# A change to a kernel

A Trainium2 kernel in Tile. Each change is traced through the code before it is run; then its result is given, and at the end why.

## The inputs

From the reference program:

~~~python
D_MODEL = 1024
BATCH = 1
SEQ = 256
DEPTH = 2
CHUNK = 64
N_A_LAYERS = max(1, DEPTH // 2)
N_B_LAYERS = DEPTH - N_A_LAYERS
GLA_HEADS = 4
GLA_DK = D_MODEL // 2 // GLA_HEADS
GLA_DV = D_MODEL // GLA_HEADS
GLA_GATE_RANK = 16
GLA_GATE_TAU = 16.0
GLA_HK = GLA_HEADS * GLA_DK
GLA_HV = GLA_HEADS * GLA_DV
GLA_IN = 2 * GLA_HK + 2 * GLA_HV + GLA_GATE_RANK
DIFF_HEADS = 8
DIFF_DH = D_MODEL // (2 * DIFF_HEADS)
DIFF_DV = 2 * DIFF_DH
DIFF_QK = DIFF_HEADS * DIFF_DH
Q_BLOCK = 128
REL_BUCKETS = 32
REL_MAX_DIST = 128
MOE_GROUPS = 4
MOE_EXPERTS_PER_GROUP = 4
MOE_EXPERTS = MOE_GROUPS * MOE_EXPERTS_PER_GROUP
MOE_TOPK = 2
MOE_FF = D_MODEL // 2
DEEPNORM_ALPHA = (2.0 * DEPTH) ** 0.25
DEEPNORM_BETA = (8.0 * DEPTH) ** -0.25
LN_EPS = 1e-5
NEG_INF = -1e30
kernel_name = 'hybrid_gla_diffattn_hmoe_yoco'
_drawn_inputs = setup_inputs
def setup_inputs(seed: int = 0) -> dict:
    key = jax.random.key(seed)
    ks = jax.random.split(key, 24)
    def nrm(k, shape, scale):
        return jax.random.normal(k, shape, jnp.float32) * scale
    D = D_MODEL
    return {
        'x': nrm(ks[0], (BATCH, SEQ, D), 1.0),
        'a_w_in': nrm(ks[1], (N_A_LAYERS, D, GLA_IN), D ** -0.5),
        'a_w_gate2': nrm(ks[2], (N_A_LAYERS, GLA_GATE_RANK, GLA_HK), GLA_GATE_RANK ** -0.5),
        'a_b_gate': nrm(ks[3], (N_A_LAYERS, GLA_HK), 0.1),
        'a_g_norm': 1.0 + nrm(ks[4], (N_A_LAYERS, GLA_HV), 0.02),
        'a_w_out': nrm(ks[5], (N_A_LAYERS, GLA_HV, D), GLA_HV ** -0.5 * DEEPNORM_BETA),
        'kv_w': nrm(ks[6], (D, 2 * DIFF_QK + DIFF_HEADS * DIFF_DV), D ** -0.5),
        'b_w_q': nrm(ks[7], (N_B_LAYERS, D, 2 * DIFF_QK), D ** -0.5),
        'b_lam_q1': nrm(ks[8], (N_B_LAYERS, DIFF_DH), 0.1),
        'b_lam_k1': nrm(ks[9], (N_B_LAYERS, DIFF_DH), 0.1),
        'b_lam_q2': nrm(ks[10], (N_B_LAYERS, DIFF_DH), 0.1),
        'b_lam_k2': nrm(ks[11], (N_B_LAYERS, DIFF_DH), 0.1),
        'b_g_sub': 1.0 + nrm(ks[12], (N_B_LAYERS, DIFF_DV), 0.02),
        'b_w_out': nrm(ks[13], (N_B_LAYERS, DIFF_HEADS * DIFF_DV, D), (DIFF_HEADS * DIFF_DV) ** -0.5 * DEEPNORM_BETA),
        'rel_table': nrm(ks[14], (REL_BUCKETS, DIFF_HEADS), 0.2),
        'moe_w_group': nrm(ks[15], (DEPTH, D, MOE_GROUPS), D ** -0.5),
        'moe_b_group': nrm(ks[16], (DEPTH, MOE_GROUPS), 0.01),
        'moe_w_router': nrm(ks[17], (DEPTH, D, MOE_EXPERTS), D ** -0.5),
        'moe_b_router': nrm(ks[18], (DEPTH, MOE_GROUPS, MOE_EXPERTS_PER_GROUP), 0.01),
        'moe_w_gate': nrm(ks[19], (DEPTH, MOE_EXPERTS, D, MOE_FF), D ** -0.5),
        'moe_w_up': nrm(ks[20], (DEPTH, MOE_EXPERTS, D, MOE_FF), D ** -0.5),
        'moe_w_down': nrm(ks[21], (DEPTH, MOE_EXPERTS, MOE_FF, D), MOE_FF ** -0.5 * DEEPNORM_BETA),
        'ln_g': 1.0 + nrm(ks[22], (DEPTH, 2, D), 0.02),
        'ln_b': nrm(ks[23], (DEPTH, 2, D), 0.02),
    }
def setup_inputs(seed=0):
    import zlib
    import numpy as np
    out = dict(_drawn_inputs(seed))
    spreads = {}
    factors = {'a_b_gate': 4.601,
     'a_g_norm': 7.799,
     'b_lam_k1': 8.0,
     'b_lam_q2': 8.0,
     'b_g_sub': 8.0,
     'moe_b_group': 7.457,
     'moe_b_router': 7.872}
    for name, (base, spread) in spreads.items():
        noise = np.random.default_rng([zlib.crc32(name.encode()), seed]).standard_normal(out[name].shape)
        drawn = base * np.exp(spread * noise) if base else spread * noise
        out[name] = jnp.asarray(drawn.astype(out[name].dtype))
    for name, factor in factors.items():
        out[name] = (out[name] * factor).astype(out[name].dtype)
    return out
~~~

## The kernel

This version passes the check below. Parts that the changes do not touch are left out, as marked.

~~~python
import contextlib
import math
import numpy as np
import concourse.bass as bass
import concourse.tile as tile
from concourse import mybir
from concourse._compat import with_exitstack
F32 = mybir.dt.float32
F32R = mybir.dt.float32r
I32 = mybir.dt.int32
AF = mybir.ActivationFunctionType
ALU = mybir.AluOpType
# ... lines 13 to 15 left out
D = 1024
S = 256
KC = D // 128
E = 16
FF = 512
ALPHA = math.sqrt(2.0)
# ... lines 22 to 29 left out
NPB = 73 + 512
R_BR, R_LAM, R_BG = 0, 40, 296
@with_exitstack
def body(ctx, tc, x, w_in, wa_out, kv_w, wq, wb_out, wg, wu, wd, gate2, rows, rtab, lng, lnb, cblob, pblob, onehot, out):
    nc = tc.nc
    pe, act, dve, pool, sp = nc.tensor, nc.scalar, nc.vector, nc.gpsimd, nc.sync
    const = ctx.enter_context(tc.tile_pool(name="const", bufs=1))
    ringp = ctx.enter_context(tc.tile_pool(name="ring", bufs=RING))
    spare = ctx.enter_context(tc.tile_pool(name="spare", bufs=1))
    small = ctx.enter_context(tc.tile_pool(name="small", bufs=1))
    psum = ctx.enter_context(tc.tile_pool(name="psum", bufs=1, space=PSUM))
    dram = ctx.enter_context(tc.tile_pool(name="dram", bufs=1, space=DRAM))
    uid = [0]
    def nm(s):
        uid[0] += 1
        return f"{s}{uid[0]}"
    def pA():
        return psum.tile([128, 512], F32, tag="A", bufs=4, name=nm("pA"))
    def pB():
        return psum.tile([128, 512], F32, tag="B", bufs=2, name=nm("pB"))
    def pC():
        return psum.tile([128, 512], F32, tag="C", bufs=2, name=nm("pC"))
    def sm(shape, tag, dt=F32, bufs=2):
        return small.tile(shape, dt, tag=tag, bufs=bufs, name=nm(tag))
    act.preload_act_table_set("natural_log_exp_and_others")
    cb = const.tile([128, NCB], F32, name="cb")
    xa = const.tile([128, 2, D], F32, name="xa")
# ... lines 57 to 59 left out
    ident = ident_r.bitcast(F32)
    zero_r = const.tile([128, 1], F32R, name="zero_r")
    iota = cb[:, C_IO:C_IO + 64]
    pb = const.tile([128, NPB], F32, name="pb")
# ... lines 64 to 79 left out
        for _ in range(3):
# ... lines 81 to 83 left out
    def split_w(pool_, t, k, scale=None):
        src = t[k // 4][:, k % 4]
        hi = pool_.tile([128, 512], F32R, tag="hi", bufs=3, name=nm("hi"))
        last_hi[0] = hi
        lo = pool_.tile([128, 512], F32R, tag="lo", bufs=2, name=nm("lo"))
# ... lines 89 to 95 left out
    def mm3(o, l, r, first, last, skip=False):
# ... lines 97 to 99 left out
    def proj_tok(pool_, t, xs, evac=None, scale=None):
        ps = [pA(), pA()]
        ws = []
# ... lines 103 to 117 left out
    def proj_T(pool_, t, x_, evac, side=iter(())):
        ps = [pA(), pA()]
        for k in range(KC):
# ... lines 121 to 123 left out
            for c in range(4):
                w = slice(c * 128, c * 128 + 128)
                o = ps[c // 2][:, (c % 2) * 256:(c % 2) * 256 + 256]
                mm3(o, (hi[:, w], lo[:, w]), (x_[0][:, k], x_[1][:, k]), k == 0 and c % 2 == 0, k == KC - 1, True)
        for j in range(2):
            evac(j, ps[j])
    def transposes(src, evac, kps=range(4)):
        for kp in kps:
            p = pC()
            for kk in range(2):
                k = 2 * kp + kk
                for b in range(2):
                    pe.transpose(p[:, kk * 256 + b * 128:kk * 256 + b * 128 + 128], src[:, b, k * 128:(k + 1) * 128], ident)
            evac(kp, p)
    def split_T(hl):
        def ev(kp, p):
            pv = p.rearrange("p (k t) -> p k t", k=2)
            hi, lo = hl(kp)
            act.activation(hi, pv, AF.Copy)
            dve.tensor_sub(lo, pv, hi)
        return ev
    def bcast_row(r, tile_):
        p = tile_()
# ... lines 147 to 152 left out
        act.activation(junk(), v, AF.Square, accum_out=st[1][:, b, h:h + 1])
    def norm_stats():
        return sm([128, 2, 2], "lns"), sm([128, 2, 2], "lnq")
    def norm_mean(st):
        nd = sm([128, 2], "lnm")
# ... lines 158 to 174 left out
        act.activation(y, var, AF.Abs_reciprocal_sqrt, bias=cb[:, C_EPS:C_EPS + 1])
# ... lines 176 to 180 left out
        return ringp.tile([128, 2048], F32, tag="ring", name=nm("W"))
# ... lines 182 to 196 left out
    def load_moe(layer, res):
        n, spares = 0, []
        for e in range(E):
            gu, dn = [], []
            res.append((gu, dn))
            for j in range(6):
# ... lines 203 to 213 left out
                else:
                    t = t.rearrange("p (k f) -> p k f", k=2)
                    sp.dma_start(t, wd[layer, e, (j - 4) * 256:(j - 4) * 256 + 256].rearrange("(k p) f -> p k f", p=128))
                    dn.append(t)
        yield
    def spare_tile(i, shape, dt, name):
        return spare.tile(shape, dt, tag=f"x{i}", bufs=1, name=name)
# ... lines 221 to 235 stand in the diff
        sp.dma_start(u_f, cblob[:, C_U:C_U + 128])
        sp.dma_start(lrw[:, :, 0:16], w_in[0, :, 3072:3088].rearrange("(k p) f -> p k f", p=128))
        for c in range(4):
            sp.dma_start(g2[32 * c:32 * c + 16], gate2[0])
        sp.dma_start(g2[16:17], rows[0:1, R_BG:R_BG + 512])
# ... lines 241 to 247 left out
    sp.dma_start(rt, rtab)
    sp.dma_start(pb, pblob)
    sp.dma_start(rw, rows[0:1, 0:R_LAM])
# ... lines 251 to 257 stand in the diff
    W_o0 = [load_cols([(wa_out[0], j * 512, 512)]) for j in range(2)]
    moe_loads = load_moe(0, M0)
    next(moe_loads)
# ... lines 261 to 267 stand in the diff
        next(moe_loads)
        late["T1"] = T1
        late["v"] = [load_cols([(kv_w, 1024, 512)])]
        late["p"] = [load_cols([(wq[0], h * 128, 128), (wq[0], 512 + h * 128, 128), (kv_w, h * 128, 128), (kv_w, 512 + h * 128, 128)]) for h in range(4)]
        late["v"].append(load_cols([(kv_w, 1536, 512)]))
        late["o"] = [load_cols([(wb_out[0], j * 512, 512)]) for j in range(2)]
# ... lines 274 to 280 stand in the diff
        dve.tensor_add(sel_r, ident[0:64, 0:32], ident[0:64, 32:64])
        act.activation(u_r, u_f, AF.Copy)
        act.activation(lnr, lnf, AF.Copy)
        dve.tensor_sub(lnr[32:64], lnf[32:64], lnr[32:64])
        for layer in range(2):
            i = 2 * layer
# ... lines 287 to 293 stand in the diff
                dve.tensor_reduce(r[:, j], a[:, :, 0:20].rearrange("p k e -> p e k"), op=ALU.add, axis=AX.X)
            p = pC()
            pe.matmul(p[:, 0:40], ones, r.rearrange("p j e -> p (j e)"), start=True, stop=True)
            pe.matmul(p[:, 20:40], ones[0:1, :], rw[:, R_BR + 20 * layer:R_BR + 20 * layer + 20], start=False, stop=True, skip_group_check=True)
            rb = const.tile([128, 2, 20], F32, name=f"rowb{layer}")
            dve.tensor_copy(rb, p[:, 0:40].rearrange("p (j e) -> p j e", j=2))
            wrg.append(t)
# ... lines 301 to 310 stand in the diff
        dve.tensor_reduce(ls[:, 0:2], lp, op=ALU.add, axis=AX.X)
        act.activation(ls[:, 0:2], ls[:, 0:2], AF.Exp)
        dve.tensor_sub(ls[:, 2:3], ls[:, 1:2], ls[:, 0:1])
        dve.tensor_scalar(ls[:, 3:4], ls[:, 2:3], -LAM0, None, op0=ALU.add)
        p = pB()
        pe.matmul(p[:, 0:1], ones[0:1, :], ls[:, 3:4], start=True, stop=True)
        nlam = sm([128, 1], "nlam", bufs=1)
        dve.tensor_copy(nlam, p[:, 0:1])
# ... lines 319 to 325 stand in the diff
            for i in range(2):
# ... lines 327 to 340 stand in the diff
        junk = lambda: mp.tile([128, 512], F32, tag="hi", bufs=3, name=nm("junk"))
        pl = pB()
        for h in range(2):
            ps = proj_tok(mp, slots[h], xs, scale=scale)
            if h == 1:
                act.activation(sm([128, 2], "warm"), last_hi[0][:, 0:2], AF.Abs_reciprocal_sqrt, scale=0.0, bias=1.0)
            for b in range(2):
                add_branch(st, ps[b], b, h, junk)
            for b in range(2):
# ... lines 350 to 353 left out
                xt, src = xtf(h, b), p.rearrange("p (k t) -> p k t", k=4)
# ... lines 355 to 360 left out
        nd = norm_mean(st)
        lt = mp.tile([128, S], F32, tag="hi", bufs=3, name=nm("lt"))
        dve.tensor_copy(lt, pl[:, 0:256])
        rstd = norm_rstd(st, nd)
# ... lines 365 to 369 left out
        for b in range(2):
            bs = slice(b * 20, b * 20 + 20)
            dve.scalar_tensor_tensor(lgf[:, bs], rowb[layer][:, 0], nd[:, b:b + 1], pl[:, bs], op0=ALU.mult, op1=ALU.add)
        for b in range(2):
            bs = slice(b * 20, b * 20 + 20)
            dve.scalar_tensor_tensor(lgf[:, bs], lgf[:, bs], rstd[:, b:b + 1], rowb[layer][:, 1], op0=ALU.mult, op1=ALU.add)
        return lg, rstd, nd, fold
# ... lines 377 to 384 stand in the diff
                with tc.issue_after(getattr(after, "ins", after)):
# ... lines 386 to 396 stand in the diff
            with tc.issue_after(fold.ins if hasattr(fold, "ins") else fold):
                for i in range(14):
                    zero(y[i // 2 % 2][i % 2])
            for i in range(4):
                if i:
# ... lines 402 to 412 stand in the diff
            pp = pC()
            sv = sel.rearrange("p b g e -> p b (g e)")
            pe.matmul(pp[:, 0:32], u_r, sel.rearrange("p b g e -> p (b g e)"), start=True, stop=True)
            pe.matmul(pp[:, 16:32], ones_r, sv[:, 0], start=False, stop=True, skip_group_check=True)
            pc = pB()
            pe.matmul(pc[0:1, 0:16], ones_r[:, 0:1], sv[:, 0], start=True, stop=False)
            pe.matmul(pc[0:1, 0:16], ones_r[:, 0:1], sv[:, 1], start=False, stop=True)
            cnt = sm([1, E + 1], "cnt", I32)
            dve.tensor_copy(cnt[:, 0:E], pc[0:1, 0:16])
            dve.tensor_reduce(cnt[:, E:E + 1], pc[0:1, 0:EARLY], op=ALU.max, axis=AX.X)
            posm = sm([128, 2, 16], "posm")
            dve.scalar_tensor_tensor(posm, sv, -OFF, pp[:, 0:32].rearrange("p (b e) -> p b e", b=2), op0=ALU.mult, op1=ALU.add)
            OH = {}
            def one_hot(g):
                OH[g] = mp.tile([128, 2, 4, 64], F32R, tag="OH", bufs=2, name=nm("OH"))
                for b in range(2):
                    dve.tensor_tensor(OH[g][:, b],
# ... lines 430 to 462 stand in the diff
                comb = sm([128, 2, 4, 4], "comb")
                dve.tensor_mul(comb, exv[:, :, 1:5], top)
                sg = sm([128, 2, 4], "sg")
                dve.tensor_reduce(sg, comb, op=ALU.add, axis=AX.X)
                s1 = sm([128, 2], "s1")
                dve.tensor_reduce(s1, exv[:, :, 0], op=ALU.add, axis=AX.X)
                dve.tensor_mul(sg, sg, s1.unsqueeze(2).broadcast_to([128, 2, 4]))
                dve.reciprocal(sg, sg)
                dve.tensor_mul(sg, sg, goh)
                dve.tensor_mul(comb, comb, sg.unsqueeze(3).broadcast_to([128, 2, 4, 4]))
                return comb.rearrange("p b g e -> p b (g e)")
            def s_prep(e, ohv, m, tag="st", bufs=2):
# ... lines 475 to 480 left out
                st = mp.tile([128, S], F32R, tag=tag, bufs=bufs, name=nm("st"))[0:2 * m]
                dve.tensor_scalar(st, p[0:2 * m, 0:256], 0.0, None, op0=ALU.is_gt)
                ws = sm([128, 1], "w" + tag, bufs=bufs)
                jk = mp.tile([128, S], F32, tag="jk", bufs=1, name=nm("jk"))
                act.activation(jk[0:2 * m], p[0:2 * m, 0:256], AF.Copy, accum_out=ws[0:2 * m])
                return st, ws
            def gu_part(e, js, xg, p, nt):
                m, fw = 128 // nt, FF // nt
                for j in js:
                    w = M[e][0][j]
                    for kk in range(2):
                        k = 2 * j + kk
                        for c in range(nt):
                            mm = pe.matmul(p[c * m:c * m + m, 0:2 * fw].rearrange("p (g f) -> p g f", g=2), xg(k), w[:, :, kk, c * fw:c * fw + fw],
                                           start=k == 0, stop=k == KC - 1)
                return mm
# ... lines 497 to 503 left out
            def tr_part(h, nt, filler=0):
                n = 4 // nt
                pt = pC()
                for c in range(n):
                    mm = pe.transpose(pt[:, c * 128:c * 128 + 128], h[:, c * 128:c * 128 + 128], ident)
                warm(filler, mm)
                ht = mp.tile([128, n, 128], F32, tag="ht", bufs=2, name=nm("ht"))
                dve.tensor_copy(ht, pt[:, 0:n * 128].rearrange("p (c t) -> p c t", c=n))
                return ht
            def down_part(e, ht, ws, nt, filler=0):
                m, n, w = 128 // nt, 4 // nt, D // nt
                p = [pB(), pC()]
                for q in range(4):
                    for c in range(nt):
                        mm = pe.matmul(p[2 * c // nt][c * m:c * m + m, 0:w], ht[:, q % n, (q // n) * m:(q // n) * m + m], M[e][1][q // 2][:, q % 2, c * w:c * w + w],
                                  start=q == 0, stop=q == 3)
                warm(filler, mm)
                o = [mp.tile([128, 512], F32R, tag="o", bufs=2, name=nm("o"))[0:2 * m] for _ in range(2)]
                for c in range(nt):
                    h, f = 2 * c // nt, slice(c * w % 512, c * w % 512 + w)
                    src, a = p[h][c * m:c * m + m, 0:w], h * m
                    hi, lo = o[h][a:a + m, f], o[h][m - a:2 * m - a, f]
                    act.activation(hi, src, AF.Copy, scale=ws[a:a + m, 0:1])
                    dve.scalar_tensor_tensor(lo, src, ws[a:a + m, 0:1], hi, op0=ALU.mult, op1=ALU.subtract)
                return o
            def scatter(st, o, last):
                for b in range(2):
                    for c in range(2):
                        mm = pe.matmul(y[b][c], st[:, b * 128:b * 128 + 128], o[c], start=False, stop=last, skip_group_check=True)
                return mm
            def overflow(e, base, nt):
                m, w, n = 128 // nt, D // nt, KC // nt
                oh = mp.tile([128, 2, 64], F32, tag="ohx", bufs=1, name=nm("ohx"))
                pm = sm([128, 2], "pmx", bufs=1)
                dve.tensor_scalar(pm, posm[:, :, e], -float(base), None, op0=ALU.add)
# ... lines 539 to 548 stand in the diff
                p = pC()
                for j in range(n):
                    mm = pe.transpose(p[:, j * 128:j * 128 + 128], xr[:, j * 128:j * 128 + 128], ident)
                warm(3, mm)
                xg = mp.tile([128, KC, m], F32, tag="o", bufs=2, name=nm("xgx"))
                xv = xg.rearrange("p (c j) m -> p j c m", j=n)
                gv, bv = (pb[:, c:c + KC].rearrange("p (c j) -> p j c", j=n).unsqueeze(3).broadcast_to([128, n, nt, m]) for c in (gcol, bcol))
                dve.tensor_mul(xv, p[:, 0:w].rearrange("p (j c m) -> p j c m", j=n, c=nt), gv)
                dve.tensor_add(xv, xv, bv)
                p = pB()
                warm(4, gu_part(e, range(4), lambda k: xg[:, k], p, nt))
                h = act_part(p, nt, "jk")
                st, ws = s_prep(e, lambda b: oh[:, b, 0:m], m, "sl", 1)
                warm(4, scatter(st, down_part(e, tr_part(h, nt, 2), ws, nt, 8), True))
            def general(e):
                n = nc.values_load(cnt[0:1, e:e + 1], min_val=0, max_val=S)
                with tc.If(n > 64):
                    overflow(e, 64, 4)
                    with tc.If(n > 96):
                        overflow(e, 96, 2)
                        with tc.If(n > 160):
# ... lines 570 to 588 stand in the diff
                g = e // 4
                if e % 4 == 0 and e:
                    one_hot(g)
                    gather_group(g)
                sl4 = slice((e % 4) * 64, (e % 4) * 64 + 64)
                xg = lambda k, t=xg_tiles[g], s=sl4: t[:, k, s]
                p = pB()
                gu_part(e, (0, 1), xg, p, 2)
                if prev is not None:
                    o = down_part(e - 1, tr_part(prev[0], 2), prev[2], 2)
                sp_ = s_prep(e, lambda b: OH[g][:, b, e % 4], 64)
                mm = gu_part(e, (2, 3), xg, p, 2)
                if e > 12:
                    warm(4, mm)
                if prev is not None:
                    scatter(prev[1], o, False)
                h = act_part(p, 2)
                if e >= EARLY:
# ... lines 607 to 617 stand in the diff
                            for a in (hi, lo):
                                pe.matmul(y[b][h], ident_r, a, start=False, stop=False, skip_group_check=True)
                if e == 9 and layer:
                    gb = spare_tile(0, [128, 2, 2, 512], F32, "gb")
                    for i in range(2):
                        for h in range(2):
                            act.activation(gb[:, i, h], bcast_row(8 * i + 4 * layer + 2 + h, pC), AF.Copy)
                if e == 9 and side:
                    side()
            o = down_part(E - 1, tr_part(prev[0], 2), prev[2], 2)
            act.activation(sm([128, 2], "warm"), o[0][:, 0:2], AF.Abs_reciprocal_sqrt, scale=0.0, bias=1.0)
            scatter(prev[1], o, True)
            if layer == 0:
                p = pB()
                for i in range(20):
                    zero(p)
            mv, bn = sm([128, 2, 2], "mv"), sm([128, 2, 2, 6], "bn")
            hs = [slice(0, 512), slice(512, 1024)]
            rstd = [sm([128, 1], "rstd") for _ in range(2)]
            nd = sm([128, 2], "lnm")
            junk = lambda: mp.tile([128, 512], F32, tag="o", bufs=2, name=nm("junk"))
# ... lines 639 to 660 left out
            for b in range(2):
                if layer == 0:
                    nr = sm([128, 1], "nr")
# ... lines 664 to 672 left out
            def last(b, h):
# ... lines 674 to 679 left out
    xhi = mp.tile([128, KC, S], F32R, tag="xhi", name="xThi")
    xlo = spare_tile(0, [128, KC, S], F32R, "xTlo")
# ... lines 682 to 690 left out
    xs = lambda k: (xhi[:, k], xlo[:, k])
# ... lines 692 to 695 left out
    def gate():
        pl = pB()
        for r in range(4):
# ... lines 699 to 705 stand in the diff
        for b in range(2):
            pe.matmul(pd[:, 16 + b:17 + b], lrT[:, b * 128:b * 128 + 128], cb[:, C_SUM:C_SUM + 1], start=True, stop=True)
        dve.tensor_copy(s, pd[:, 16:18])
        for b in range(2):
            pz = pB()
            pe.matmul(pz, lrT[:, b * 128:b * 128 + 128], g2, start=True, stop=True)
# ... lines 712 to 755 left out
    def head_scan(h, qT, kd, v):
        st = None
        po = pC()
        for b in range(2):
            pk = [pB(), pB()]
            for cc in range(2):
                rs = slice(cc * 64, cc * 64 + 64)
# ... lines 763 to 769 stand in the diff
                    dve.scalar_tensor_tensor(ns, st, dec[:, h, c:c + 1], pk[cc][:, 0:256], op0=ALU.mult, op1=ALU.add)
                st = ns
                pe.matmul(po[cc * 64:cc * 64 + 64, b * 256:b * 256 + 256], qT[:, c * 64:c * 64 + 64], ns, start=True, stop=True)
        act.activation(o_sb[:, :, h * 256:h * 256 + 256], po.rearrange("p (b d) -> p b d", b=2), AF.Copy)
    o_sb = None
    prev = None
    for h in range(4):
# ... lines 777 to 780 left out
        if prev is not None:
            head_scan(h - 1, *prev)
        prev = cur
        if h == 1:
            for b in range(2):
                pool.tensor_scalar(xa[:, b], xa[:, b], ALPHA, s[:, b:b + 1], op0=ALU.mult, op1=ALU.add)
    head_scan(3, *prev)
# ... lines 788 to 794 stand in the diff
    og = []
    srt = spare_tile(1, [128, 2, 2, 512], F32, "srt")
    for j in range(2):
        sr = srt[:, j]
        proj_tok(mp, W_r[j], xs, lambda b, p: act.activation(sr[:, b], p, AF.Silu))
# ... lines 800 to 807 left out
            t = mp.tile([128, 2, 4, S], F32R, tag="xhi", name="ogT1")
# ... lines 809 to 824 left out
    with tc.tile_pool(name="mix1", bufs=1) as mp:
        xhi = mp.tile([128, KC, S], F32R, tag="xhi", name="x1Thi")
        xlo = mp.tile([128, KC, S], F32R, tag="xlo", name="x1Tlo")
        def affine_T(kp, p):
            f = mp.tile([128, 2, 256], F32, tag="sc", bufs=2, name=nm("f"))
            for kk in range(2):
                k = 2 * kp + kk
                g, bb = pb[:, P_G + 8 + k:P_G + 9 + k], pb[:, P_B + 8 + k:P_B + 9 + k]
                pk = p[:, kk * 256:kk * 256 + 256]
                act.activation(xhi[:, k], pk, AF.Identity, scale=g, bias=bb)
                if kk:
                    act.activation(f[:, kk], pk, AF.Identity, scale=g, bias=bb)
                else:
                    dve.tensor_scalar(f[:, kk], pk, g, bb, op0=ALU.mult, op1=ALU.add)
            dve.tensor_sub(xlo[:, 2 * kp:2 * kp + 2], f, xhi[:, 2 * kp:2 * kp + 2])
# ... lines 840 to 858 stand in the diff
                    sc = mp.tile([128, 2, 256], F32, tag="sc", bufs=2, name=nm("sc"))
                    m_ = sm([128, 2], "mrow", bufs=4)
                    for w in range(2):
                        pe.matmul(p[:, w * 256:w * 256 + n], qk[rs, w, b * 128:b * 128 + 128], qk[rs, 2 + w, 0:n], start=True, stop=True)
                    for w in range(2):
                        dve.tensor_tensor_reduce(out=sc[:, w, 0:n], in0=p[:, w * 256:w * 256 + n], in1=T[:, h, 256 - n:256], scale=1.0, scalar=3e38,
                                                 op0=ALU.add, op1=ALU.min, accum_out=m_[:, w:w + 1])
                    for w in range(2):
                        act.activation(sc[:, w, 0:n], sc[:, w, 0:n], AF.Exp, scale=-1.0, bias=m_[:, w:w + 1], accum_out=es[:, b, h, w:w + 1])
                    c_ = sm([128, 1], "crow", bufs=4)
                    dve.reciprocal(c_, es[:, b, h, 1:2])
                    dve.scalar_tensor_tensor(c_, c_, nlam[:, 0:1], es[:, b, h, 0:1], op0=ALU.mult, op1=ALU.mult)
                    wv = wt_[:, b:2 * b + 1].rearrange("p c k -> p (c k)")
# ... lines 872 to 886 stand in the diff
                pe.matmul(o1, wt[:, 1], v[:, 0, hs], start=True, stop=False)
                pe.matmul(o1, wt[:, 2], v[:, 1, hs], start=False, stop=True)
            return po
        def pv_norm(hp, po):
            ssq = sm([128, 2, 2], "ssq1")
            fac = sm([128, 2, 2], "fac")
            r1 = sm([128, 2, 2], "r1")
            for b in range(2):
                for hh in range(2):
                    act.activation(og[:, b, hp * 256 + hh * 128:hp * 256 + hh * 128 + 128], po[:, b * 256 + hh * 128:b * 256 + hh * 128 + 128], AF.Square, accum_out=ssq[:, b, hh:hh + 1])
            dve.reciprocal(r1, es[:, :, 2 * hp:2 * hp + 2, 0])
            dve.tensor_mul(fac, r1, r1)
            dve.tensor_mul(fac, fac, ssq)
            dve.tensor_scalar(fac, fac, 1.0 / 128, EPS, op0=ALU.mult, op1=ALU.add)
            rr = newton_rsqrt(fac, [128, 2, 2], "df")
            dve.tensor_mul(rr, rr, r1)
            dve.tensor_mul(og[:, :, hp * 256:hp * 256 + 256].rearrange("p b (h d) -> p b h d", h=2), po.rearrange("p (b h d) -> p b h d", b=2, h=2),
                           rr.unsqueeze(3).broadcast_to([128, 2, 2, 128]))
        ws = []
        for hp in range(4):
# ... lines 907 to 920 stand in the diff
        xtq = mp.tile([128, 2, 4, 128], F32, tag="qk", name="xtq")
        xt1 = lambda h, b: xtq[:, b] if h else mp.tile([128, 4, 128], F32, tag="sc", bufs=2, name=nm("xts"))
        rt_ = out_norm(mp, 1, late["o"], lambda k: (ohi[:, k], olo[:, k]), lambda k: gsub[:, 0:1], xt1)
    moe(1, M1, *rt_)
def _rel_onehot():
# ... lines 926 to 928 left out
    for lo, v in ((12, 9), (16, 10), (23, 11), (32, 12), (46, 13), (64, 14), (91, 15)):
        large = np.where(n >= lo, v, large)
    bucket = np.where(rel > 0, 16, 0) + np.where(n < 8, n, large)
    oh = np.zeros((32, 384), np.float32)
    oh[bucket, np.arange(384)] = 1.0
# ... lines 934 to 948 left out
def kernel(**inputs):
# ... lines 950 to 956 left out
        np.pad(wr, ((0, 0), (0, 0), (0, 12))).reshape(2, KC, 128, 32).transpose(2, 0, 1, 3).reshape(128, 512)], axis=1)
# ... lines 958 to 969 left out
    for name, v in arrs:
        v = np.ascontiguousarray(v)
        arrays[f"in_{name}_dram"] = v
        args.append(nc.dram_tensor(f"in_{name}_dram", v.shape, mybir.dt.from_np(v.dtype), kind="ExternalInput").ap())
    args.append(nc.dram_tensor("out_0_dram", (1, S, D), F32, kind="ExternalOutput").ap())
# ... lines 975 to 978 left out
~~~

## The check

Each version is built for the chip and then run in the instruction-level simulator with its race detector on. The run must end, and the outputs must be finite and agree with the reference within bounds. A version can fail by a data race, a semaphore race, a deadlock, NaN or inf, wrong values, a read of memory that it has not written, or a refusal by the build. The simulator fills memory that was never written with NaN and refuses most reads of bytes that still belong to an earlier tile. Tile gives a tile its slot at its first write; tiles of one tag take their slots in the order in which the code first writes them, while other ready work may be reordered; a deadlock over slots is found when the kernel is built. The race detector takes semaphore waits and drains, with what follows from them, as order. Queue order serves between TensorE's matmuls and transposes, except in the row-tile case below; on another engine it does not order a compute instruction's write after an earlier compute instruction's read, whatever the distance. It also counts as data races, when nothing orders them, two engines on one PSUM bank and 32-partition quadrant, reads included; two matmuls from different row tiles of one tiling mode into one bank and quadrant; and two Pool instructions in which different Q7 cores both read or both write the same 16 partitions, the cores being counted from each operand's start partition. A wait on an engine's compute instruction covers its earlier compute instructions. Most reads of SBUF or PSUM bytes last written under another tensor's name are refused, padding included.

## Change 1, to the kernel above

~~~diff
--- before.py
+++ after.py
@@ -221,15 +221,17 @@
     M0, M1 = [], []
     mix0 = tc.tile_pool(name="mix0", bufs=1)
     mp = mix0.__enter__()
-    id_f, u_f = (mp.tile([128, 128], F32, tag="state", bufs=3, name=nm("cf")) for _ in range(2))
+    scr = spare_tile(2, [128, 2048], F32, "scr")
+    jk = scr[:, 1280:1536]
+    id_f, u_f = scr[:, 0:128], scr[:, 256:384]
     act.dma_start(id_f, cblob[:, C_ID:C_ID + 128])
     dve.tensor_copy(ident_r, id_f)
     dve.tensor_scalar(ones_r, id_f, 0.0, 1.0, op0=ALU.mult, op1=ALU.add)
     dve.tensor_scalar(zero_r, id_f[:, 0:1], 0.0, None, op0=ALU.mult)
-    lrw = mp.tile([128, KC, 32], F32, tag="jk", name="lrw")
+    lrw = jk.rearrange("p (k f) -> p k f", k=KC)
     pool.memset(lrw, 0.0)
     pool.memset(lrw[:, :, 17:18], 1.0)
-    g2 = mp.tile([128, 512], F32, tag="g2", name="g2")
+    g2 = scr[:, 768:1280]
     dve.memset(g2, 0.0)
     def gate_loads():
         sp.dma_start(cb, cblob[:, 0:NCB])
@@ -251,7 +253,7 @@
     for i, w in enumerate((lng, lnb)):
         for j in range(2):
             sp.dma_start(lnf[32 * j + 16 * i:32 * j + 16 * i + 16], w.rearrange("l i (q f) -> (l i q) f", f=256))
-    lamv = mp.tile([1, 256], F32, tag="lamv", name="lamv")
+    lamv = scr[0:1, 1536:1792]
     sp.dma_start(lamv, rows[0:1, R_LAM:R_LAM + 256])
     W_h += [load_cols(head_cols(h)) for h in range(1, 4)]
     W_r = [load_cols([(w_in[0], 2048 + j * 512, 512)]) for j in range(2)]
@@ -261,7 +263,7 @@
     tvd = dram.tile([8, 384], F32, name="tvd")
     late = {}
     def late_loads():
-        moe_loads.send([spare_tile(j, [128, 2048], F32, nm("W")) for j in range(2)])
+        moe_loads.send([spare_tile(j, [128, 2048], F32, nm("W")) for j in (2, 0, 1)])
         T1 = spare_tile(1, [128, 8, 256], F32, "T1")
         tap = tvd[:]
         sp.dma_start(T1, bass.AP(tensor=tap.tensor, offset=tap.offset, ap=[[1, 128], [384, 8], [1, 256]]))
@@ -274,7 +276,7 @@
         late["m"] = load_moe(1, M1)
         next(late["m"])
     def last_loads():
-        late["m"].send([spare_tile(j, [128, 2048], F32, nm("W")) for j in range(2)])
+        late["m"].send([spare_tile(j, [128, 2048], F32, nm("W")) for j in (2, 0, 1)])
         next(late["m"])
     wrg, rowb = [], []
     def constants():
@@ -287,7 +289,7 @@
             w = pb[:, P_WR + 256 * layer:P_WR + 256 * layer + 256].rearrange("p (k e) -> p k e", k=KC)
             t = const.tile([128, KC, 32], F32, name=f"wrg{layer}")
             pool.tensor_mul(t, w, pb[:, P_G + 8 * i:P_G + 8 * i + 8].unsqueeze(2).broadcast_to([128, KC, 32]))
-            u = mp.tile([128, KC, 32], F32, tag="jk", name=nm("wb"))
+            u = jk.rearrange("p (k e) -> p k e", k=KC)
             pool.tensor_mul(u, w, pb[:, P_B + 8 * i:P_B + 8 * i + 8].unsqueeze(2).broadcast_to([128, KC, 32]))
             r = sm([128, 2, 20], "rsum", bufs=1)
             for j, a in enumerate((t, u)):
@@ -301,10 +303,10 @@
             rowb.append(rb)
         p = pB()
         pe.matmul(p[0:8, 0:384], rt, oh32, start=True, stop=True)
-        tv = mp.tile([8, 384], F32, tag="g2", name="tv")
+        tv = g2[0:8, 0:384]
         dve.tensor_scalar(tv, p[0:8, 0:384], -1.0, None, op0=ALU.mult)
         pool.dma_start(tvd, tv)
-        lp = mp.tile([1, 2, 64], F32, tag="lp", name="lp")
+        lp = scr[0:1, 1792:1920].rearrange("p (q f) -> p q f", q=2)
         ls = sm([1, 4], "ls", bufs=1)
         for q in range(2):
             dve.tensor_mul(lp[:, q], lamv[:, q * 128:q * 128 + 64], lamv[:, q * 128 + 64:q * 128 + 128])
@@ -319,7 +321,7 @@
         gsub = sm([128, 1], "gsub", bufs=1)
         dve.tensor_scalar(gsub, pb[:, P_GS:P_GS + 1], 1.0 - LAM0, None, op0=ALU.mult)
         return nlam, gsub
-    def residual(idx, scale):
+    def residual(idx, dst):
         s = sm([128, 2, 2], "hsum2")
         for h in range(2):
             hs = slice(h * 512, h * 512 + 512)
@@ -327,14 +329,14 @@
                 p = bcast_row(8 * i + 2 * idx + h, pC)
                 for b in range(2):
                     if i == 0:
-                        dve.scalar_tensor_tensor(xa[:, b, hs], xa[:, b, hs], scale(b), p, op0=ALU.mult, op1=ALU.mult)
+                        dve.scalar_tensor_tensor(dst[:, b, hs], xa[:, b, hs], ALPHA, p, op0=ALU.mult, op1=ALU.mult)
                     else:
-                        dve.scalar_tensor_tensor(xa[:, b, hs], p, ALPHA, xa[:, b, hs], op0=ALU.mult, op1=ALU.add, accum_out=s[:, b, h:h + 1])
+                        dve.scalar_tensor_tensor(dst[:, b, hs], p, ALPHA, dst[:, b, hs], op0=ALU.mult, op1=ALU.add, accum_out=s[:, b, h:h + 1])
                     yield
         m = sm([128, 2], "piv")
         for b in range(2):
             dve.tensor_scalar(m[:, b:b + 1], s[:, b, 0:1], s[:, b, 1:2], -1.0 / D, op0=ALU.add, op1=ALU.mult)
-            dve.tensor_scalar(xa[:, b], xa[:, b], m[:, b:b + 1], None, op0=ALU.add)
+            dve.tensor_scalar(dst[:, b], dst[:, b], m[:, b:b + 1], None, op0=ALU.add)
             yield
     def out_norm(mp, layer, slots, xs, scale, xtf):
         st = norm_stats()
@@ -377,8 +379,6 @@
     def moe(layer, M, lg, rstd, nd, fold, side=None):
         with tc.tile_pool(name=f"moe{layer}", bufs=1) as mp:
             xg_tiles = {}
-            xhi = mp.tile([128, 2, D], F32R, name="xhi")
-            xlo = mp.tile([128, 2, D], F32R, name="xlo")
             def zero(p, start=True):
                 return pe.matmul(p, zero_r.broadcast_to([128, 128]), zero_r.broadcast_to([128, 512]), start=start, stop=False, skip_group_check=True)
             def warm(n, after):
@@ -386,11 +386,10 @@
                     for i in range(n):
                         after = zero(y[i // 2 % 2][i % 2], False)
             y = [[pA(), pA()], [pA(), pA()]]
-            for b in range(2):
-                nr = sm([128, 1], "nr")
-                pool.tensor_mul(nr, nd[:, b:b + 1], rstd[:, b:b + 1])
-                act.activation(xhi[:, b], xa[:, b], AF.Identity, scale=rstd[:, b:b + 1], bias=nr)
-                pool.tensor_scalar(xa[:, b], xa[:, b], nd[:, b:b + 1], rstd[:, b:b + 1], op0=ALU.add, op1=ALU.mult)
+            nr = sm([128, 1], "nr")
+            pool.tensor_mul(nr, nd[:, 1:2], rstd[:, 1:2])
+            act.activation(xa[:, 1], xa[:, 1], AF.Identity, scale=rstd[:, 1:2], bias=nr)
+            pool.tensor_scalar(xa[:, 0], xa[:, 0], nd[:, 0:1], rstd[:, 0:1], op0=ALU.add, op1=ALU.mult)
             for b in range(2):
                 for c in range(2):
                     zero(y[b][c])
@@ -402,11 +401,11 @@
                     dve.tensor_tensor(cmp_[:, :, i, 0:i], lg[:, :, 0:i], lg[:, :, i:i + 1].broadcast_to([128, 10, i]), op=ALU.is_ge)
                 if i < 3:
                     dve.tensor_tensor(cmp_[:, :, i, i + 1:4], lg[:, :, i + 1:4], lg[:, :, i:i + 1].broadcast_to([128, 10, 3 - i]), op=ALU.is_gt)
-            rank = sm([128, 10, 4], "rank")
+            rank = sm([128, 10, 4], "rank", bufs=1)
             dve.tensor_reduce(rank, cmp_, op=ALU.add, axis=AX.X)
             goh = sm([128, 2, 4], "goh")
             dve.tensor_scalar(goh, rank[:, 0:10:5], 0.5, None, op0=ALU.is_lt)
-            top = sm([128, 2, 4, 4], "top")
+            top = sm([128, 2, 4, 4], "top", bufs=1)
             dve.tensor_scalar(top, rank.rearrange("p (b g) e -> p b g e", b=2)[:, :, 1:5], 1.5, None, op0=ALU.is_lt)
             sel = sm([128, 2, 4, 4], "sel", F32R)
             dve.tensor_mul(sel, top, goh.unsqueeze(3).broadcast_to([128, 2, 4, 4]))
@@ -430,33 +429,34 @@
                                       posm[:, b, 4 * g:4 * g + 4].unsqueeze(2).broadcast_to([128, 4, 64]),
                                       iota.unsqueeze(1).broadcast_to([128, 4, 64]), op=ALU.is_equal)
             gcol, bcol = P_G + 16 * layer, P_B + 16 * layer
-            def gather(ohs, n, evac):
-                per = min(512 // n, KC)
+            def split_x(k, eng):
+                t = mp.tile([128, 2, 2, 128], F32R, tag="xs", bufs=4, name=nm("xs"))
+                x_ = xa[:, :, k * 128:k * 128 + 128]
+                act.activation(t[:, 0], x_, AF.Copy)
+                eng.tensor_sub(t[:, 1], x_, t[:, 0])
+                return t
+            def gather_group(g, xs=()):
+                t = mp.tile([128, KC, 256], F32, tag="xg", bufs=1, name=nm("xg"))
+                xs = list(xs)
                 for k in range(KC):
-                    if k % per == 0:
-                        p = pC()[:, 0:per * n].rearrange("p (k s) -> p k s", k=per)
-                    q = 0
-                    for xs in (xhi, xlo):
-                        for b in range(2):
-                            pe.matmul(p[:, k % per], xs[:, b, k * 128:(k + 1) * 128], ohs(b), start=q == 0, stop=q == 3)
-                            q += 1
-                    if k % per == per - 1:
-                        evac(k + 1 - per, p)
-            def gather_group(g):
-                t = mp.tile([128, KC, 256], F32, tag="xg", bufs=1, name=nm("xg"))
-                def evac(k, p):
-                    for i in range(2):
-                        gc, bc = (pb[:, c + k + i:c + k + i + 1] for c in (gcol, bcol))
-                        if k % 4:
-                            act.activation(t[:, k + i], p[:, i], AF.Identity, scale=gc, bias=bc)
-                        else:
-                            dve.tensor_scalar(t[:, k + i], p[:, i], gc, bc, op0=ALU.mult, op1=ALU.add)
-                gather(lambda b: OH[g][:, b].rearrange("p e s -> p (e s)"), 256, evac)
+                    if k % 2 == 0:
+                        p = pC().rearrange("p (k s) -> p k s", k=2)
+                    if k >= len(xs):
+                        xs.append(split_x(k, dve))
+                    for q in range(4):
+                        pe.matmul(p[:, k % 2], xs[k][:, q // 2, q % 2], OH[g][:, q % 2].rearrange("p e s -> p (e s)"), start=q == 0, stop=q == 3)
+                    if k % 2:
+                        for i in range(2):
+                            gc, bc = (pb[:, c + k - 1 + i:c + k + i] for c in (gcol, bcol))
+                            if k % 4 == 3:
+                                act.activation(t[:, k - 1 + i], p[:, i], AF.Identity, scale=gc, bias=bc)
+                            else:
+                                dve.tensor_scalar(t[:, k - 1 + i], p[:, i], gc, bc, op0=ALU.mult, op1=ALU.add)
                 xg_tiles[g] = t
             def combine():
                 mx = sm([128, 10], "mx")
                 dve.tensor_reduce(mx, lg, op=ALU.max, axis=AX.X)
-                ex = sm([128, 10, 4], "ex")
+                ex = sm([128, 10, 4], "ex", bufs=1)
                 dve.tensor_sub(ex, lg, mx.unsqueeze(2).broadcast_to([128, 10, 4]))
                 act.activation(ex, ex, AF.Exp)
                 exv = ex.rearrange("p (b g) e -> p b g e", b=2)
@@ -539,10 +539,9 @@
                 for b in range(2):
                     dve.tensor_scalar(oh[:, b], iota, pm[:, b:b + 1], None, op0=ALU.is_equal)
                 p = pC()
-                for q in range(4):
+                for b in range(2):
                     for c in range(nt):
-                        mm = pe.matmul(p[c * m:c * m + m, 0:w], oh[:, q // 2, 0:m], (xhi, xlo)[q % 2][:, q // 2, c * w:c * w + w].bitcast(F32),
-                                       start=q == 0, stop=q == 3)
+                        mm = pe.matmul(p[c * m:c * m + m, 0:w], oh[:, b, 0:m], xa[:, b, c * w:c * w + w], start=b == 0, stop=b == 1)
                 warm(3, mm)
                 xr = mp.tile([128, w], F32, tag="o", bufs=2, name=nm("xr"))
                 act.activation(xr, p[:, 0:w], AF.Copy)
@@ -570,19 +569,14 @@
                             overflow(e, 160, 2)
                             with tc.If(n > 224):
                                 overflow(e, 224, 4)
+            xs0 = [split_x(k, pool) for k in range(4)]
             n = nc.values_load(cnt[0:1, E:E + 1], min_val=0, max_val=S)
             with tc.If(n > 64):
                 cw = combine()
-                for b in range(2):
-                    dve.tensor_sub(xlo[:, b], xa[:, b], xhi[:, b])
                 for e in range(EARLY):
                     general(e)
             one_hot(0)
-            for h in range(2):
-                hs = slice(h * 512, h * 512 + 512)
-                pool.tensor_sub(xlo[:, 0, hs], xa[:, 0, hs], xhi[:, 0, hs])
-                dve.tensor_sub(xlo[:, 1, hs], xa[:, 1, hs], xhi[:, 1, hs])
-            gather_group(0)
+            gather_group(0, xs0)
             cw = combine()
             prev = None
             for e in range(E):
@@ -607,11 +601,12 @@
                     general(e)
                 prev = (h, *sp_)
                 if e == 5:
-                    for _ in residual(2 * layer, lambda b: ALPHA):
+                    xr = spare_tile(2, [128, 2, D], F32, "xr")
+                    for _ in residual(2 * layer, xr):
                         pass
                     for b in range(2):
                         for h in range(2):
-                            v = xa[:, b, h * 512:h * 512 + 512]
+                            v = xr[:, b, h * 512:h * 512 + 512]
                             hi, lo = (mp.tile([128, 512], F32R, tag="o", bufs=2, name=nm("res")) for _ in range(2))
                             act.activation(hi, v, AF.Copy)
                             dve.tensor_sub(lo, v, hi)
@@ -699,7 +694,7 @@
             for c in range(4):
                 k = 4 * (r // 2) + c
                 pe.matmul(pl[32 * c:32 * c + 32, 0:256], lrw[:, k], xs(k)[r % 2].bitcast(F32), start=r == 0, stop=r == 3)
-        lrT = mp.tile([128, S], F32, tag="jk", name="lrT")
+        lrT = jk
         dve.tensor_scalar(lrT, pl[:, 0:256], cb[:, C_ONE:C_ONE + 1], None, op0=ALU.add)
         yield
         pd = pC()
@@ -763,7 +758,7 @@
                 pe.matmul(pk[cc][:, 0:256], kd[rs, b], v[rs, b], start=True, stop=True)
             for cc in range(2):
                 c = 2 * b + cc
-                ns = mp.tile([128, 256], F32, tag="state", bufs=3, name=nm("state"))
+                ns = scr[:, c % 3 * 256:c % 3 * 256 + 256]
                 if c == 0:
                     dve.tensor_copy(ns, pk[cc][:, 0:256])
                 else:
@@ -788,7 +783,6 @@
     ssq = sm([128, 2, 4], "ssq", bufs=1)
     for h in range(4):
         for b in range(2):
-            jk = mp.tile([128, 256], F32, tag="jk", bufs=1, name=nm("jk"))
             act.activation(jk, o_sb[:, b, h * 256:h * 256 + 256], AF.Square, accum_out=ssq[:, b, h:h + 1])
     dve.tensor_scalar(ssq, ssq, 1.0 / 256, EPS, op0=ALU.mult, op1=ALU.add)
     rs_ = newton_rsqrt(ssq, [128, 2, 4], "gla")
@@ -840,19 +834,20 @@
         transposes(xa, affine_T)
         xs = lambda k: (xhi[:, k], xlo[:, k])
         v, T = spare_tile(1, [128, 2, D], F32, "v1"), late["T"]
-        steps = residual(1, lambda b: ALPHA)
+        steps = residual(1, xa)
         def proj_v(j):
             proj_tok(mp, late["v"][j], xs, lambda b, p: act.activation(v[:, b, j * 512:j * 512 + 512], p, AF.Copy))
         proj_v(0)
+        es = sm([128, 2, 8, 2], "es", bufs=1)
+        wx = spare_tile(2, [128, 5, 3, 128], F32, "wx")
         last_loads()
-        es = sm([128, 2, 8, 2], "es", bufs=1)
         og = v
         def scores(hp, qk):
             res = []
             for hh in range(2):
                 h = 2 * hp + hh
                 rs = slice(hh * 64, hh * 64 + 64)
-                wt_ = mp.tile([128, 3, 128], F32, tag="ws", bufs=4, name=nm("ws"))
+                wt_ = wx[:, h % 4]
                 for b in range(2):
                     n = 128 * (b + 1)
                     p = pB()
@@ -872,15 +867,18 @@
                     dve.scalar_tensor_tensor(wv, sc[:, 1, 0:n], c_[:, 0:1], sc[:, 0, 0:n], op0=ALU.mult, op1=ALU.add)
                 res.append(wt_)
             return res
-        def pv_sums(hp, ws, wtag="wt", bufs=1):
+        def pv_T(ws, tile_):
+            pt = pC()
+            for c in range(3):
+                pe.transpose(pt[:, c * 128:c * 128 + 128], ws[:, c], ident)
+            wt = tile_()
+            dve.tensor_copy(wt, pt[:, 0:384].rearrange("p (c q) -> p c q", c=3))
+            return wt
+        def pv_sums(hp, wts):
             po = pA()
             for hh in range(2):
                 h = 2 * hp + hh
-                pt = pC()
-                for c in range(3):
-                    pe.transpose(pt[:, c * 128:c * 128 + 128], ws[hh][:, c], ident)
-                wt = mp.tile([128, 3, 128], F32, tag=wtag, bufs=bufs, name=nm("wt"))
-                dve.tensor_copy(wt, pt[:, 0:384].rearrange("p (c q) -> p c q", c=3))
+                wt = wts[hh]()
                 hs = slice(h * 128, h * 128 + 128)
                 o0, o1 = po[:, hh * 128:hh * 128 + 128], po[:, 256 + hh * 128:256 + hh * 128 + 128]
                 pe.matmul(o0, wt[:, 0], v[:, 0, hs], start=True, stop=True)
@@ -907,14 +905,17 @@
             qk = mp.tile([128, 4, S], F32, tag="qk", bufs=1, name=nm("qk"))
             proj_T(mp, late["p"][hp], (xhi, xlo), lambda j, p: act.activation(qk[:, 2 * j:2 * j + 2], p.rearrange("p (h t) -> p h t", h=2), AF.Copy, scale=1.0 if j else -0.125), side=steps)
             if hp in (1, 2):
-                pv_norm(hp - 1, pv_sums(hp - 1, ws[hp - 1]))
+                pv_norm(hp - 1, pv_sums(hp - 1, [lambda w=w: pv_T(w, lambda: wx[:, 4]) for w in ws[hp - 1]]))
             ws.append(scores(hp, qk))
+        wtq = mp.tile([128, 2, 3, 128], F32, tag="qk", name="wtq")
+        wts = [pv_T(w, lambda i=i: wtq[:, i]) for i, w in enumerate(ws[2])]
         proj_v(1)
+        wts += [pv_T(w, lambda: mp.tile([128, 3, 128], F32, tag="sc", bufs=2, name=nm("wt"))) for w in ws[3]]
         ohi = mp.tile([128, KC, S], F32R, tag="xhi", name="og1Thi")
         olo = mp.tile([128, KC, S], F32R, tag="xlo", name="og1Tlo")
         ogl = split_T(lambda kp: (ohi[:, 2 * kp:2 * kp + 2], olo[:, 2 * kp:2 * kp + 2]))
+        pos = [pv_sums(hp, [lambda w=w: w for w in wts[2 * hp - 4:2 * hp - 2]]) for hp in (2, 3)]
         transposes(og, ogl, range(2))
-        pos = [pv_sums(hp, ws[hp], "sc", 2) for hp in (2, 3)]
         for hp in (2, 3):
             pv_norm(hp, pos[hp - 2])
             transposes(og, ogl, range(hp, hp + 1))
~~~

### Trace

1. Hunks in the diff's order.
- Setup: `scr` in spare tag `x2` (8 KiB) replaces tags `state`, `jk`, `g2`, `lamv` and `lp`. Views: `id_f` 0:128, `u_f` 256:384, `g2` 768:1280, `jk` 1280:1536, `lamv` 1536:1792, `lp` 1792:1920.
- `late_loads` and `last_loads` send three spares, in the order `(2, 0, 1)`.
- `constants`: `u`, `tv` and `lp` become views of `scr`.
- `residual` takes a destination `dst`.
- `moe`: `xhi`/`xlo` go; `xa` is normalised in place; `rank`, `top` and `ex` get one buffer; `split_x` with tag `xs` (4 buffers); a new `gather_group`.
- `overflow` gathers from `xa` in F32.
- At `e == 5`, `xr` in tag `x2` takes the residual.
- `gate`, `head_scan` and the `ssq` loop use `scr`.
- Layer 1: `wx` `[128, 5, 3, 128]` in tag `x2` replaces tag `ws`; transposed weights go to `wx[:, 4]`, `wtq` and tag `sc`.

2. Do the views of `scr` overlap while live? Head scan states sit at `c % 3 * 256`: c=0 at 0, c=1 at 256, c=2 at 512, c=3 at 0 again, so they end at 768, below `g2`. They cover `id_f` and `u_f`, which share the tile, so the write after read is tracked. For c=3, `st` is at 512 and `ns` at 0: no in-place clash. All columns fit in 2048.

3. Can `tv = g2[0:8, 0:384]` destroy `g2` before `gate` reads it? The call to `constants` is in left-out lines. Before the change, `tv` took the single buffer of tag `g2`, which needed every access to the old tile finished; a code order with the gate matmul later would have locked there. So `constants` follows the reads in code order. The same argument covers `lrw`, `lrT` and `u` in `jk`. Sizes agree: 8 × 32 = 256 = S.

4. `late_loads`: W in `x2` needs `scr` released. `T1` reads `tvd`, which `constants` writes, so `constants` comes earlier in code; the `ssq` loop precedes `srt`, whose slot `x1` is also given up to these loads. Nothing printed uses `scr` afterwards.

5. `residual(2 * layer, xr)`: with i=0, `dst` is written from `xa` times ALPHA times `p`; with i=1, `dst` is read and written, with the sum taken. All of `xr` is written for both b and both h before the pivot and the `ident_r` matmuls read it. `xa` stays normalised, which groups 2 and 3 (at e=8 and 12) need. `residual(1, xa)` reduces to the old in-place form.

6. Normalisation: half 1 is `xa*rstd + nd*rstd`, half 0 is `(xa + nd)*rstd`; they are the same function. ScalarE and Pool work on different halves, all operands in SBUF.

7. `split_x` and `gather_group`: `t[:, 0]` is hi and `t[:, 1]` lo, each `[128, 2, 128]`. For q = 0..3 the pairs are (hi, b0), (hi, b1), (lo, b0), (lo, b1), with `OH[g][:, q % 2]`, 256 columns. At k=0 and k=1 the two halves of one bank fill. The start at k=1 clears the written-bits of the bank, but the first half is already complete, and the Trainium skill's PSUM page says that bits, not data, are cleared. For k=1 the evacuation writes `t[:, 0:2]`, for k=3 `t[:, 2:4]`, for k=7 `t[:, 6:8]`. `xs0` fills four slots; k=4 takes the slot of k=0, whose matmuls are already in the code. No slot cycle appears.

8. `overflow`: with nt=4, m=32 and w=256; with nt=2, m=64 and w=512. Each c has its own quadrants, with start at b=0 and stop at b=1. Both operands are F32. The one-buffer `ex` is finished within each `combine`, and `rank` and `top` are made once per layer.

9. Tag `x2` in layer 1. Quoted in code order:
`proj_v(0)`
`es = sm(...)`
`wx = spare_tile(2, [128, 5, 3, 128], F32, "wx")`
`last_loads()`
Where is `wx` first written? The `tile()` call writes nothing. `es` is a different tile. The first write to `wx` is in `scores`, through `wt_ = wx[:, h % 4]` and `wv = wt_[:, b:2 * b + 1]...`, then `dve.scalar_tensor_tensor(wv, ...)`. `scores` is called from the `for hp in range(4)` loop, after `last_loads()`.

10. What does `last_loads` write? It sends `[spare_tile(j, ...) for j in (2, 0, 1)]` into `late["m"]`, then calls `next`. The generator's advances are one `next` in `late_loads`, this `send` and this `next`. The last `yield` of `load_moe` stands after its loop, and without a yield for each advance `next` would raise. The third advance is the last, and `moe` uses the tiles of every expert, so by then every `sp.dma_start` of layer 1's experts is traced. The lines that pick a spare are left out; the spares are there to be load destinations, so the x2 spare gets its DMA here.

11. The order of first writes in `x2` is then: `scr`, layer 0's W, `xr`, layer 1's W, `wx`, layer 1's `xr`. Tag `x2` has `bufs=1`. So `wx` gets its slot only after layer 1's W is released, hence after the `gu_part` or `down_part` matmuls of `moe(1, M1, ...)` that read it. Those matmuls take their inputs from `lg`, `xa` and the gather, which follow `out_norm(mp, 1, ...)`, which reads `ohi`/`olo`, made from `og`. `og` is made from `pv_sums`, which multiplies transposes of `wx`. The chain closes on itself: `wx` waits for W, W's readers wait for attention, and attention waits for `wx`.

12. Can reordering rescue it? Other ready work may move, but tiles of one tag are first written in code order, so `wx` cannot overtake the DMA. The contrast with `v` is telling: `v` in `x1` is first written inside `proj_v(0)`, before `last_loads()`, so it holds its slot before the W of `x1`. `wx` has no such write.

13. Remaining places. `wx[:, 4]` is reused by successive `pv_T` calls, each through a lambda just before its matmuls, so the write after read is tracked. `wtq` takes tag `qk` after the last `qk` reads in `scores(3)`; `ws[3]` uses the two `sc` slots after the last `sc` use. `xtq` takes `qk` after `wtq`'s matmuls. These close.

14. Weighing: the arithmetic, regions and PSUM groups agree with the earlier version. The one fault is the slot order in tag `x2`, certain on every schedule and met when the kernel is built, before any value is computed. The residual doubt is the left-out spare selection. The forecast is a slot deadlock found by the build.

Verdict before the run: it deadlocks (chance of passing: 7 in 100).

### Result

The version deadlocked.

~~~text
DeadlockException: Deadlock detected!
Tile sc2120_11288 (needed by I-11292, InstCustomDveAnt from kernel.py::859) is waiting for a slot of tag 'sc' of pool 'mix1' (bufs=2); all of that tag's slots are held by sc2112_11262, sc2116_11275.
Tile lo2179_11582 (needed by I-11584, InstTensorTensor from kernel.py::91) is waiting for a slot of tag 'lo' of pool 'mix1' (bufs=2); all of that tag's slots are held by lo2175_11550, lo2177_11566.
Tile hi2181_11601 (needed by I-11603, InstActivation from kernel.py::90) is waiting for a slot of tag 'hi' of pool 'mix1' (bufs=3); all of that tag's slots are held by hi2174_11549, hi2176_11565, hi2178_11581.
Tile pB2155_11494 (needed by I-11497, InstMatmult from kernel.py::857) is waiting for a slot of tag 'B' of pool 'psum' (bufs=2); all of that tag's slots are held by pB2119_11287, pB2123_11300.
Tile W278_1264 (needed by I-1265, InstDMACopy from kernel.py::212) is waiting for a slot of tag 'ring' of pool 'ring' (bufs=16); all of that tag's slots are held by W262_1216, W263_1221, W264_1226, W265_1231, W266_1236, W267_1238, W268_1240, W269_1242, W270_1244, W271_1246, W272_1248, W273_1251, W274_1254, W275_1257, W276_1260, W277_1262.
Tile wx_10909 (needed by I-11273, InstTensorScalarPtr from kernel.py::867) is waiting for a slot of tag 'x2' of pool 'spare' (bufs=1); all of that tag's slots are held by W2010_10910.
Tile W2011_10911 (needed by I-10914, InstDMACopy from kernel.py::216) is waiting for a slot of tag 'x0' of pool 'spare' (bufs=1); all of that tag's slots are held by T_7370.
Tile W2012_10912 (needed by I-10915, InstDMACopy from kernel.py::212) is waiting for a slot of tag 'x1' of pool 'spare' (bufs=1); all of that tag's slots are held by v1_10823.
If the tiles on a line above must be live at the same time, raise bufs= for their tag or give some of them another tag.
  line 976, in kernel: with tile.TileContext(nc) as tc:
~~~

## Trying a fix

Steps 9 to 12 of the trace found this fault. The message's line for wx_10909 confirms it: I-11273, the write at kernel.py::867, waits for the single slot of tag x2, held by W2010_10910. A repair must put a first write of wx before that load; calling last_loads after the first scores does so.

~~~diff
--- before.py
+++ after.py
@@ -841,5 +841,4 @@
         es = sm([128, 2, 8, 2], "es", bufs=1)
         wx = spare_tile(2, [128, 5, 3, 128], F32, "wx")
-        last_loads()
         og = v
         def scores(hp, qk):
@@ -908,4 +907,6 @@
                 pv_norm(hp - 1, pv_sums(hp - 1, [lambda w=w: pv_T(w, lambda: wx[:, 4]) for w in ws[hp - 1]]))
             ws.append(scores(hp, qk))
+            if hp == 0:
+                last_loads()
         wtq = mp.tile([128, 2, 3, 128], F32, tag="qk", name="wtq")
         wts = [pv_T(w, lambda i=i: wtq[:, i]) for i, w in enumerate(ws[2])]
~~~

After scores(0), wx, T and v have all been written, so the three spare loads wait only for attention, and attention waits for none of them. No printed line between the old and new call loads a tile of the ring. The remaining risk is the spare in x2 at layer 1: its expert must finish before xr at e == 5. Layer 0 uses the same generator and got past that point. Value or race faults hidden by the lock remain possible. Chance of passing: 80 in 100.

The patched version passed the check.

The run confirms that the build finds a slot order and the check passes; the patched version was not run on a chip. The patch cures the fault for the check and keeps `wx` in `x2`. It gives up the load call ahead of `scores(0, qk)`. A write to `wx` before the early call is another possible mend, untested. The forecast's "A repair must" is too strong: keeping the `x2` spare out of `last_loads`, or giving `wx` a slot that no load takes, would also break this cycle; neither was run. Which expert's load takes the `x2` spare at layer 1 is decided in left-out lines, so the forecast on `xr` rested on them; the pass shows that no lock came of it. The forecast's "have all been written" holds for first writes only: `proj_v(1)` writes half of `v` later.

## Why change 1 failed

Tile gives a slot at the first write, and tiles of one tag are first written in code order, so a tile whose readers depend on another tile of a one-slot tag must be first written after it. Before the change the weights lay in tag `ws`, with four buffers, and `last_loads` sent only spares 0 and 1, so the early call did no harm.

On a chip. The build stops while the instructions are being ordered, so no program exists and nothing reaches a chip.

The trace in hindsight. The forecast was right. Steps 9 to 12 decided it, and the runs bear them out. Step 10 leaned on left-out spare selection; the message settles that the `x2` spare of layer 1 is taken by a load. Step 4's ordering of `late_loads` and step 3's placing of `constants` also rested on left-out call sites; the pass of the patched version agrees with them without showing those lines. The ground that step 3 gave, that the other code order would have locked, does not follow: a wait for the old tile's readers does not lock by itself, it does where, for one, those readers depend on the waiting tile, and no printed line makes the gate matmul depend on `tv`. The closures of step 13 stand unchanged in the patched version, which builds and passes with them.

To carry over. When a buffer moves into a one-slot tag that a prefetch also uses, list the first writes of that tag in code order: a `tile()` call above the prefetch reserves nothing, and the prefetched tile must not precede one that its own readers depend on.
